# A change to a kernel

A Trainium2 kernel in Tile. Each change is traced through the code before it is run; then its result is given, and at the end why.

## The inputs

From the reference program:

~~~python
D_MODEL = 1024
BATCH = 1
SEQ = 512
DEPTH = 2
CTX_LEN = 256
GRID_W = 64
D_MIX = D_MODEL
HEAD_DIM = 64
ATTN_HEADS = D_MIX // 2 // HEAD_DIM
ATTN_KV_HEADS = ATTN_HEADS // 4
ATTN_GROUP = ATTN_HEADS // ATTN_KV_HEADS
WINDOW = 128
ATTN_BLOCK = 128
ROPE_BASE = 10000.0
ROPE_AXIS_DIM = HEAD_DIM // 2
M_HEADS = D_MIX // 4 // HEAD_DIM
M_WIDTH = M_HEADS * HEAD_DIM
M_CHUNK = 64
G_HEADS = D_MIX // 4 // HEAD_DIM
G_WIDTH = G_HEADS * HEAD_DIM
G_CHUNK = 64
GLA_RANK = 16
GLA_TAU = 16.0
D_FF = 4 * D_MODEL
EPS = 1e-6
IN_SPLITS = (ATTN_HEADS * HEAD_DIM, ATTN_KV_HEADS * HEAD_DIM, ATTN_KV_HEADS * HEAD_DIM,
             M_WIDTH, M_WIDTH, M_WIDTH, M_WIDTH, 2 * M_HEADS, 2 * M_HEADS,
             G_WIDTH, G_WIDTH, G_WIDTH, G_WIDTH, 2 * GLA_RANK)
IN_COLS = sum(IN_SPLITS)
kernel_name = 'hymba_style_flow_backbone'
F32 = jnp.float32
_drawn_inputs = setup_inputs
def setup_inputs(seed: int = 0) -> dict:
    key = jax.random.key(seed)
    ks = jax.random.split(key, 20)
    def nrm(k, shape, scale):
        return jax.random.normal(k, shape, F32) * scale
    return {
        'x': nrm(ks[0], (BATCH, SEQ, D_MODEL), 1.0),
        'c': nrm(ks[1], (BATCH, D_MODEL), 1.0),
        'ctx': nrm(ks[2], (BATCH, CTX_LEN, D_MODEL), 1.0),
        'c_ctx': nrm(ks[3], (D_MODEL,), 1.0),
        'w_ada': nrm(ks[4], (DEPTH, D_MODEL, 6 * D_MODEL), 0.5 * D_MODEL ** -0.5),
        'b_ada': nrm(ks[5], (DEPTH, 6 * D_MODEL), 0.02),
        'norm1_g': 1.0 + nrm(ks[6], (DEPTH, D_MODEL), 0.05),
        'norm2_g': 1.0 + nrm(ks[7], (DEPTH, D_MODEL), 0.05),
        'w_in': nrm(ks[8], (DEPTH, D_MODEL, IN_COLS), D_MODEL ** -0.5),
        'attn_sink': nrm(ks[9], (DEPTH, ATTN_HEADS), 0.5),
        'm_i_bias': nrm(ks[10], (DEPTH, 2, M_HEADS), 0.1),
        'm_f_bias': 3.0 + 3.0 * jax.random.uniform(ks[11], (DEPTH, 2, M_HEADS), F32),
        'm_norm_g': 1.0 + nrm(ks[12], (DEPTH, M_WIDTH), 0.05),
        'g_wa2': nrm(ks[13], (DEPTH, 2, GLA_RANK, G_WIDTH), GLA_RANK ** -0.5),
        'g_ba': nrm(ks[14], (DEPTH, 2, G_WIDTH), 0.1),
        'g_norm_g': 1.0 + nrm(ks[15], (DEPTH, G_WIDTH), 0.05),
        'w_out': nrm(ks[16], (DEPTH, D_MIX, D_MODEL), D_MIX ** -0.5),
        'w_mlp1': nrm(ks[17], (DEPTH, D_MODEL, D_FF), D_MODEL ** -0.5),
        'w_mlp2': nrm(ks[18], (DEPTH, D_FF, D_MODEL), D_FF ** -0.5),
        'final_g': 1.0 + nrm(ks[19], (D_MODEL,), 0.05),
    }
def setup_inputs(seed=0):
    import zlib
    import numpy as np
    out = dict(_drawn_inputs(seed))
    spreads = {}
    factors = {'norm1_g': 2.731,
     'attn_sink': 64.0,
     'm_i_bias': 64.0,
     'm_norm_g': 8.0,
     'g_ba': 8.0,
     'g_norm_g': 8.0,
     'norm2_g': 2.782}
    for name, (base, spread) in spreads.items():
        noise = np.random.default_rng([zlib.crc32(name.encode()), seed]).standard_normal(out[name].shape)
        drawn = base * np.exp(spread * noise) if base else spread * noise
        out[name] = __import__('jax').numpy.asarray(drawn.astype(out[name].dtype))
    for name, factor in factors.items():
        out[name] = (out[name] * factor).astype(out[name].dtype)
    return out
~~~

## The kernel

This version passes the check below. Parts that the changes do not touch are left out, as marked.

~~~python
from contextlib import ExitStack
import numpy as np
import concourse.bass as bass
import concourse.tile as tile
from concourse import mybir
from concourse._compat import with_exitstack
F32 = mybir.dt.float32
F32R = mybir.dt.float32r
I32 = mybir.dt.int32
BF16 = mybir.dt.bfloat16
AF = mybir.ActivationFunctionType
ALU = mybir.AluOpType
AX = mybir.AxisListType
PSUM = bass.MemoryType.PSUM
DRAM = bass.MemoryType.DRAM
P = 128
D = 1024
KD = D // P
DEPTH = 2
NCTX = 256
NLAT = 512
T = NCTX + NLAT
NT = T // P
DFF = 4096
HD = 64
EPS = 1e-6
NEG = -1.0e30
CH = 512
GRID_W = 64
W_COLS = {"n1": [(640, 128), (1792, 40), (2832, 32)], "ak": [(512, 128)], "aq0": [(0, 256)], "aq1": [(256, 256)],
          "mk": [(1024, 256)], "mv": [(1280, 256)], "mq": [(768, 256)], "gk": [(2064, 256)], "gv": [(2320, 256)],
          "gq": [(1808, 256)], "mo": [(1536, 256)], "gg": [(2576, 256)]}
W_AT, W_SIZE = {}, 0
# ... lines 34 to 36 left out
LAT, CTX = 0, 1
GROUPS = {CTX: (0, NCTX), LAT: (NCTX, T)}
ORDER = {0: [0, 1, 2, 3, 4, 5], 1: [1, 0, 5, 4, 3, 2]}
NST = 4
NQ = 2
HIP = 3000
NDR = 4
# ... lines 44 to 55 left out
    inv = (10000.0 ** (-np.arange(0, 32, 2, dtype=np.float32) / np.float32(32))).astype(np.float32)
    tok = np.arange(NLAT)
    row = (tok // GRID_W).astype(np.float32)
    col = (tok % GRID_W).astype(np.float32)
    cos = np.zeros((P, NLAT), np.float32)
    sin = np.zeros((P, NLAT), np.float32)
    for p in range(P):
        d = p % HD
        ang = ((row if d < 32 else col) * inv[d % 16]).astype(np.float32)
        cos[p] = np.cos(ang)
        sin[p] = np.sin(ang) * (-1.0 if (d % 32) < 16 else 1.0)
    bam = np.ones((P, 1), np.float32)
    bam[97] = 0.0
    a = [("ident", ident)]
    b = [("mprev", np.where(r >= s, 0.0, NEG)), ("mnext", np.where(r <= s, 0.0, NEG)),
         ("tf", tf), ("tb", tb), ("gf", gf), ("gb", gb), ("gmf", gmf), ("cm", cm), ("cmt", cmt), ("cos", cos), ("sin", sin)]
    def pack(items):
        at, o = {}, 0
        for n, v in items:
            at[n] = (o, v.shape[1])
            o += v.shape[1]
        return at, np.ascontiguousarray(np.concatenate([v for _, v in items], 1).astype(np.float32))
    return pack(a), pack(b)
(AAT, ACONST), (BAT, BCONST) = shape_constants()
class Cols:
    def __init__(self, t, off):
        self.t, self.off = t, off
    def __getitem__(self, key):
        return self.t[key[0], key[1].start - self.off:key[1].stop - self.off]
@with_exitstack
def hybrid_backbone(ctx: ExitStack, tc: tile.TileContext, aconst, front, xt, w_ada, w_in, w_out, w_mlp1, w_mlp2, head_bias,
                    head_gain, decay_w, final_g, bconst, out):
    nc = tc.nc
    V, S, G, TE = nc.vector, nc.scalar, nc.gpsimd, nc.tensor
    dma = nc.sync.dma_start
    S.preload_act_table_set("natural_log_exp_and_others")
    def sbpool(name, bufs=1, **kw):
        return tc.tile_pool(name=name, bufs=bufs, reuse_waits="tile", **kw)
    cp = ctx.enter_context(sbpool("cp"))
    hp = ctx.enter_context(sbpool("hp"))
    wp = ctx.enter_context(sbpool("wp", 2))
    stg = ctx.enter_context(sbpool("stg"))
    pp = ctx.enter_context(tc.tile_pool(name="pp", bufs=1, space=PSUM))
    dp = ctx.enter_context(tc.tile_pool(name="dp", bufs=1, space=DRAM))
    def ps_g(n=512):
        return pp.tile([P, n], F32, tag="g", name="psg", bufs=2)
    def st1(shape, name, dt=F32):
        return stg.tile(shape, dt, tag="st", name=name, bufs=NST)
    def nc1(shape, name, dt=F32):
        return stg.tile(shape, dt, tag="nc", name=name, bufs=4)
    def nx1(shape, name):
        return stg.tile(shape, F32, tag="nx", name=name, bufs=4)
    def pspool(name):
        return tc.tile_pool(name=name, bufs=1, space=PSUM, reuse_waits="tile")
    ps0 = ExitStack()
    pm0 = ps0.enter_context(pspool("pm0"))
    def ps_m(shape):
        return pm0.tile(shape, F32, tag="m", name="psm", bufs=2)
    def ps_m3(shape):
        return pm0.tile(shape, F32, tag="m3", name="psm", bufs=3)
    side_psum = {"pool": pm0}
    def ps_n(n=512):
        return side_psum["pool"].tile([P, n], F32, tag="n", name="psn", bufs=1)
    gcount = [0]
    def ps_w():
        gcount[0] += 1
        if gcount[0] % 5 > 2:
            return ps_g()
        return side_psum["pool"].tile([P, 512], F32, tag="gx", name="psg", bufs=3)
    def ps_a():
        return side_psum["pool"].tile([P, 512], F32, tag="pada", name="psa", bufs=2)
    ac = cp.tile([P, ACONST.shape[1]], F32, name="ac")
    dma(ac, aconst)
    nb = BAT["tf"][0]
    kc = {}
    def CV(n):
        if n in AAT:
            o, w = AAT[n]
            return ac[:, o:o + w]
        o, w = BAT[n]
        return kc["bk"][:, o - nb:o - nb + w]
    ident = CV("ident")
    cst = cp.tile([P, 1], F32, name="cst")
    V.memset(cst, 1.0)
    one_c = cst
    prms = cp.tile([P, DEPTH * 64], F32, name="pr")
    prm = [prms[:, l * 64:l * 64 + 64] for l in range(DEPTH)]
    sT = cp.tile([P, KD, 32], F32, name="sT")
    V.memset(sT, 0.0)
    mods = [cp.tile([P, 48, 2], F32, name=f"mods{l}") for l in range(DEPTH)]
    amod = [cp.tile([P, 2, KD, 2], F32, name=f"amod{l}") for l in range(DEPTH)]
    last_load = [None]
    def ada_rows(l, n, pool=None, bufs=None, pf=None):
        pb = (pf or ps_g)()
        ps = pb[:, 0:256]
        raws = []
        for h in range(2):
            raws.append((pool or wq["pool"]).tile([P, 4, 256], F32, tag="raw", name="raw", bufs=bufs or wq["raw"]))
            last_load[0] = dma(raws[h], w_ada[l, n, h]).ins
        sb = wp.tile([P, 256], F32, tag="adas", name="adas", bufs=2)
        with tc.high_priority(2 * HIP):
            for h in (1, 0):
                for g in range(4):
                    TE.matmul(ps[32 * g:32 * g + 32, :], lhsT=sT[:, 4 * h + g, :], rhs=raws[h][:, g, :],
                              start=(h == 1), stop=(h == 0))
            pm = ada_turn(pb)
        if pm is not None:
            ada_cols(pm)
        S.copy(sb, ps)
        held.append((l, n, sb))
    held = []
    def ada_turn(pb):
        if not held:
            return None
        pm = pb[:, 256:512].rearrange("p (j r) -> p j r", j=2)
        for j in range(2):
            TE.transpose(pm[:, j, :], held[0][2][:, j * P:(j + 1) * P], ident)
        return pm
    def ada_cols(pm):
        l, n, sb = held.pop(0)
        md = mods[l][:, n * 2:(n + 1) * 2, :]
        V.tensor_reduce(md, pm.rearrange("p j (g c) -> p j c g", g=4)[:, :, 0:2, :], axis=AX.X, op=ALU.add)
        V.tensor_tensor(md, md, prm[l][:, n * 2:(n + 1) * 2].unsqueeze(2).to_broadcast([P, 2, 2]), op=ALU.add)
        if n % 12 in (4, 5, 6, 7):
            w, d0 = n // 12, n % 12 * 2 - 8
            V.scalar_tensor_tensor(amod[l][:, w, d0:d0 + 2], mods[l][:, n * 2:(n + 1) * 2, :], 1.0,
                                   prm[l][:, 48 + 8 * w + d0:50 + 8 * w + d0].unsqueeze(2).to_broadcast([P, 2, 2]),
                                   op0=ALU.add, op1=ALU.mult)
    def ada(l, units, *a):
        for n in units:
            ada_rows(l, n, *a)
    def split(hi, lo, f):
        S.copy(hi, f)
        V.tensor_tensor(lo, f, hi.bitcast(F32), op=ALU.subtract)
    wq = {}
    def open_w(name, raw):
        wq["cm"] = sbpool(name)
        wq["pool"], wq["raw"] = wq["cm"].__enter__(), raw
    open_w("wq0", 3)
    def in_cols(l, name):
        o, n = W_AT[name]
        return lambda k0: w_in[l, o + k0 * P * n:o + (k0 + 4) * P * n].rearrange("(p k f) -> p k f", p=P, k=4)
    def load_w(src, n, order=(0, 4), pool=None):
        his, los = {}, {}
        for k0 in order:
            raw = wq["pool"].tile([P, 4, n], F32, tag="raw", name="raw", bufs=wq["raw"])
            dma(raw, src(k0))
            his[k0] = (pool or wq["pool"]).tile([P, 4, n], F32R, tag="whi", name="whi", bufs=2 if pool else 3)
            los[k0] = (pool or wq["pool"]).tile([P, 4, n], F32R, tag="wlo", name="wlo", bufs=2 if pool else 3)
            split(his[k0], los[k0], raw)
        return (lambda k, a, b: his[k & 4][:, k % 4, a:b]), (lambda k, a, b: los[k & 4][:, k % 4, a:b])
    def mm3(ps, ah, al, bh, bl, ks=range(KD), more=False):
        kw = {"skip_group_check": True} if more else {}
        for k in ks:
            TE.matmul(ps, lhsT=ah(k), rhs=bh(k), start=k == ks[0] and not more, stop=False, **kw)
            TE.matmul(ps, lhsT=ah(k), rhs=bl(k), start=False, stop=False, **kw)
            TE.matmul(ps, lhsT=al(k), rhs=bh(k), start=False, stop=k == ks[-1], **kw)
    H = [hp.tile([P, KD, T], F32R, tag=f"h{n}", name=f"h{n}") for n in "hl"]
    hh = {g: tuple(t[:, :, a:b] for t in H) for g, (a, b) in GROUPS.items()}
    def hx(t0, t1):
        grp = CTX if t0 < NCTX else LAT
        o = GROUPS[grp][0]
        xh, xl = hh[grp]
        return (lambda k: xh[:, k, t0 - o:t1 - o]), (lambda k: xl[:, k, t0 - o:t1 - o])
    ones = cp.tile([P, P], F32, name="ones")
    V.memset(ones, 1.0)
    def newton(v, new):
        y, t = new("nwy"), new("nwt")
        S.activation(y, v, AF.Ln)
        S.activation(y, y, AF.Exp, scale=-0.5)
        S.activation(t, y, AF.Square)
        V.scalar_tensor_tensor(t, t, -0.5, v, op0=ALU.mult, op1=ALU.mult)
        V.scalar_tensor_tensor(y, t, 1.5, y, op0=ALU.add, op1=ALU.mult)
        return y
    def add_square(acc, X, d, t0, t1):
        if d == 0:
            S.activation(acc[:, t0:t1], X[d][:, t0:t1], AF.Square)
            return
        for a in range(t0, t1, 256):
            sq = st1([P, 256], "sq")
            S.activation(sq, X[d][:, a:a + 256], AF.Square)
            V.tensor_tensor(acc[:, a:a + 256], acc[:, a:a + 256], sq, op=ALU.add)
    def norm_rows(acc, t0, t1, new, ps=None):
        if ps is None:
            ps = ps_n(t1 - t0)
            TE.matmul(ps, lhsT=ones, rhs=acc[:, t0:t1], start=True, stop=True)
        v = new("nv")
        V.tensor_scalar(v, ps, 1.0 / D, EPS, op0=ALU.mult, op1=ALU.add)
        return newton(v, new)
    def norm_apply(l, w, X, rs, t0, t1, d, new):
        n = t1 - t0
        grp = CTX if t0 < NCTX else LAT
        o = t0 - GROUPS[grp][0]
        hi, lo = hh[grp]
# ... lines 250 to 261 left out
    def norm_mod(l, w, X, acc, t0, t1):
        rs = norm_rows(acc, t0, t1, lambda nm: nc1([P, t1 - t0], nm))
        for d in range(KD):
            norm_apply(l, w, X, rs, t0, t1, d, nx1)
    todo = []
    def ada_some(n=1):
        for _ in range(min(n, len(todo))):
            ada(*todo.pop(0))
    def proj_T(l, name, ranges, evict, na=0):
        n = W_AT[name][1]
        hi, lo = load_w(in_cols(l, name), n)
        ada_some(na)
        for m in range(n // P):
            for t0, t1 in ranges:
                xh, xl = hx(t0, t1)
                ps = ps_g()[:, :t1 - t0]
                mm3(ps, lambda k: hi(k, m * P, (m + 1) * P), lambda k: lo(k, m * P, (m + 1) * P), xh, xl)
                evict(ps, m, t0, t1)
    def proj_N(l, name, tiles, evict, na=0):
        n = W_AT[name][1]
        hi, lo = load_w(in_cols(l, name), n)
        ada_some(na)
        for t in tiles:
            xh, xl = hx(t * P, (t + 1) * P)
            ps = ps_g()[:, :n]
            mm3(ps, xh, xl, lambda k: hi(k, 0, n), lambda k: lo(k, 0, n))
            evict(ps, t)
    def log_sigmoid(dst, src, a):
        S.activation(a, src, AF.Abs)
        S.activation(a, a, AF.Exp, scale=-1.0)
        S.activation(a, a, AF.Ln, bias=one_c)
        V.scalar_tensor_tensor(dst, src, 0.0, a, op0=ALU.min, op1=ALU.subtract)
    xdram = dp.tile([KD, P, T], F32, name="xdram")
    adram = [dp.tile([4 * P, T], F32, name=f"adram{l}") for l in range(DEPTH)]
    qdram = [dp.tile([4 * P, T], F32, name=f"qdram{l}") for l in range(DEPTH)]
    gndram = [dp.tile([T, 512], F32, name=f"gndram{l}") for l in range(DEPTH)]
    gqdram = [dp.tile([2 * P, T], F32, name=f"gqdram{l}") for l in range(DEPTH)]
    gtdram = [dp.tile([T, 512], F32, name=f"gtdram{l}") for l in range(DEPTH)]
    mrow = [dp.tile([2, 2, 4, T], F32, name=f"mrow{l}") for l in range(DEPTH)]
    bmask = cp.tile([P, 2, P], BF16, name="bmask")
    def silu_rows(pool, cr):
        ce = pool.tile([16, P], F32, tag="ce", name="ce", bufs=1)
        S.activation(ce, cr, AF.Exp, scale=-1.0)
        V.tensor_scalar(ce, ce, 1.0, None, op0=ALU.add)
        V.reciprocal(ce, ce)
        V.tensor_tensor(ce, ce, cr, op=ALU.mult)
        pc = ps_n(16)
        TE.transpose(pc, ce, ident[0:16, 0:16])
        V.tensor_copy(sT[:, :, 0:2].rearrange("p k j -> p j k"), pc.rearrange("p (j k) -> p j k", j=2))
    def param_rows(rows):
        pt = ps_n(P)
        TE.transpose(pt, rows, ident)
        V.tensor_copy(prms, pt)
    xpool = sbpool("xp", side="right")
    xp = xpool.__enter__()
    X = [xp.tile([P, T], F32, tag=f"x{d}", name=f"x{d}") for d in range(KD)]
    acc = xp.tile([P, T], F32, tag="acc", name="acc")
    NW = 200
    RALL = [(NCTX, T), (0, NCTX)]
    R3 = [(NCTX, NCTX + 256), (NCTX + 256, T), (0, NCTX)]
    all_tiles = [2, 3, 4, 5, 0, 1]
    def n1_rows(pss, w, ks):
        hi, lo = w
        for k in ks:
            for i, t in enumerate(all_tiles):
                xh, xl_ = hx(t * P, (t + 1) * P)
                ps = pss[i // 2][:, i % 2, 0:NW]
                for n, (u, v) in enumerate(((xh(k), hi(k, 0, NW)), (xh(k), lo(k, 0, NW)), (xl_(k), hi(k, 0, NW)))):
                    TE.matmul(ps, lhsT=u, rhs=v, start=(k == 0 and n == 0 and i % 2 == 0),
                              stop=(k == KD - 1 and n == 2 and i % 2 == 1), skip_group_check=True)
    with sbpool("xl", 6) as xl:
        fr = xl.tile([P, 2 * P], F32, tag="fr", name="fr", bufs=1)
# ... lines 334 to 339 left out
        for j in range(4):
            pr = [xl.tile([P, T], F32, tag=f"sq{i}", name="sq", bufs=2) for i in range(2)]
# ... lines 342 to 348 left out
        for t0, t1 in RALL:
            rss[t0] = norm_rows(None, t0, t1, lambda nm: xl.tile([P, t1 - t0], F32, tag=f"{nm}{t0}", name=nm, bufs=1),
                                pss[t0])
        def norm_pair(j):
            for d in (2 * j, 2 * j + 1):
                for t0, t1 in RALL:
                    norm_apply(0, 0, X, rss[t0], t0, t1, d, lambda shape, nm: xl.tile(
                        [P, NLAT], F32, tag=nm, name=nm, bufs=3 if nm == "xn" else 2)[:, 0:shape[1]])
        def n1_pair(j):
            n1_rows(n1ps, n1w, (2 * j, 2 * j + 1))
        for j in range(4):
            ada_rows(0, j, xl, 9, lambda: ps_m([P, 512]))
            ada_rows(0, j + 4, xl, 9, lambda: ps_m([P, 512]))
            if j == 0:
                n1w = load_w(in_cols(0, "n1"), NW)
# ... lines 364 to 371 left out
    bias2 = cp.tile([P, DEPTH * 24], F32, name="bias")
    with tc.issue_after(last_load[0]):
        dma(bias2, head_bias.rearrange("(o n) -> o n", o=1).to_broadcast([P, DEPTH * 24]))
        bst = stg.tile([P, nb], F32, tag="st", name="bst", bufs=NST)
        dma(bst, bconst[:, 0:nb])
    V.tensor_copy(bmask.rearrange("p a r -> p (a r)"), bst)
    SHUF = [(i + 16) % 32 for i in range(32)]
    for l in range(DEPTH):
        last = l == DEPTH - 1
        outr = [(NCTX, T)] if last else RALL
        halves = [(NCTX, NCTX + 256), (NCTX + 256, T)] + ([] if last else [(0, NCTX)])
        out_tiles = list(range(2, NT)) if last else list(range(NT))
        gate_tiles = [t for t in all_tiles if t in out_tiles]
        bs = bias2[:, l * 24:l * 24 + 24]
        kcm = ExitStack()
        kp = kcm.enter_context(sbpool(f"kp{l}"))
        bk = kc["bk"] = kp.tile([P, BCONST.shape[1] - nb], F32, name="bk")
        with tc.issue_after(last_load[0]):
            dma(bk, bconst[:, nb:])
        bident = kp.tile([P, P], BF16, name="bident")
        V.tensor_copy(bident, ident)
        BD = kp.tile([P, 2, 2, 2, 2, 65], F32, name="BD")
        glr = kp.tile([P, NT, 32], F32, name="glr")
        nf = kp.tile([P, NT, 8], F32, name="nf")
        NI = kp.tile([P, NT, 64], F32, name="NI")
        NF = kp.tile([P, NT, 64], F32, name="NF")
# ... lines 398 to 402 left out
        vst = a1.tile([P, NT, 2, 2, 64], F32R, tag="vst", name="vst")
        def ev_n1(ps, t):
            V.tensor_tensor(NI[:, t:t + 2, :].rearrange("p t (d e) -> p t d e", d=2)[:, :, :, 0:4],
                            ps[:, :, 128:136].rearrange("p t (d e) -> p t d e", d=2),
                            bs[:, 8:16].rearrange("p (d e) -> p d e", d=2).unsqueeze(1).to_broadcast([P, 2, 2, 4]), op=ALU.add)
            V.tensor_tensor(nf[:, t:t + 2, :], ps[:, :, 136:144], bs[:, 16:24].unsqueeze(1).to_broadcast([P, 2, 8]), op=ALU.add)
            S.copy(glr[:, t:t + 2, :], ps[:, :, NW - 32:NW])
            split(vst[:, t:t + 2, :, 0, :], vst[:, t:t + 2, :, 1, :], ps[:, :, 0:128].rearrange("p t (k e) -> p t k e", k=2))
        if l:
            n1w = load_w(in_cols(l, "n1"), NW)
            n1ps = []
            for i, t in enumerate(all_tiles):
# ... lines 415 to 418 left out
                for k in range(KD):
                    for n, (u, v) in enumerate(((xh(k), n1w[0](k, 0, NW)), (xh(k), n1w[1](k, 0, NW)), (xl_(k), n1w[0](k, 0, NW)))):
                        TE.matmul(ps, lhsT=u, rhs=v, start=(k == 0 and n == 0 and i % 2 == 0),
                                  stop=(k == KD - 1 and n == 2 and i % 2 == 1), skip_group_check=True)
                if i % 2:
                    ev_n1(n1ps[-1], t - 1)
        else:
            for i in range(3):
                ev_n1(n1ps[i], all_tiles[2 * i])
        with tc.issue_after(last_load[0]):
            for d in range(KD):
                t0 = NCTX if last else 0
                dma(xdram[d, :, t0:T], X[d][:, t0:T])
        xpool.__exit__(None, None, None)
        ps0.close()
        todo[:] = [(l, [u]) for u in range(8, 24)]
        mix = ExitStack()
        mcm = ExitStack()
# ... lines 437 to 439 left out
        def m1(shape, name):
            return gp.tile(shape, F32, tag="m1", name=name, bufs=6)
        def m3(shape, name):
            return mp.tile(shape, F32, tag="m3", name=name, bufs=6)
        def m2(shape, name):
            return gp.tile(shape, F32, tag="m2", name=name, bufs=4)
        def g1(shape, name):
            return gp.tile(shape, F32, tag="g1", name=name, bufs=2)
        def g3(shape, name):
            return gp.tile(shape, F32, tag="g3", name=name, bufs=2)
        def g2(shape, name):
            return gp.tile(shape, F32, tag="g2", name=name, bufs=4)
        def small(pool, shape, name, bufs=2):
            return pool.tile(shape, F32, tag=name, name=name, bufs=bufs)
        def pm1(shape):
            return pq.tile(shape, F32, tag="mg1", name="psm", bufs=1)
        def pm2(shape):
            return pq.tile(shape, F32, tag="mg2", name="psm", bufs=2)
        def pg1(shape):
            return pq.tile(shape, F32, tag="gg1", name="psl", bufs=1)
        def pg2(shape):
            return pq.tile(shape, F32, tag="gg2", name="psl", bufs=2)
        bc = mp.tile([P, 512], F32, tag="bc", name="bc")
        dma(bc, head_gain[l].rearrange("(o n) -> o n", o=1).to_broadcast([P, 512]))
        def rope(raw, scale, o):
            sw = st1([P, 256], "sw")
            V.stream_shuffle(sw, raw, SHUF)
            V.scalar_tensor_tensor(sw, sw, scale, CV("sin")[:, o:o + 256], op0=ALU.mult, op1=ALU.mult)
            V.scalar_tensor_tensor(raw, raw, scale, CV("cos")[:, o:o + 256], op0=ALU.mult, op1=ALU.mult)
            G.tensor_tensor(raw, raw, sw, op=ALU.add)
        kst = [[a1.tile([P, T], F32R, tag="kst", name="kst", bufs=4) for _ in range(2)] for _ in range(2)]
        def pair_split(raw, n, dst0, dst1):
            S.copy(dst0[0:64], raw[0:64])
            V.tensor_tensor(dst0[64:128], raw[0:64], dst0[0:64].bitcast(F32), op=ALU.subtract)
            S.copy(dst1[64:128], raw[64:128])
            V.tensor_tensor(dst1[0:64], raw[64:128], dst1[64:128].bitcast(F32), op=ALU.subtract)
        def ev_k(ps, m, t0, t1):
            n = t1 - t0
            raw = st1([P, 256], "rin")[:, 0:n]
            S.copy(raw, ps)
            if t0 >= NCTX:
                rope(raw, 1.0, t0 - NCTX)
            pair_split(raw, n, kst[0][0][:, t0:t1], kst[1][1][:, t0:t1])
            S.copy(kst[0][1][64:128, t0:t1], raw[0:64])
            V.tensor_tensor(kst[0][1][0:64, t0:t1], raw[0:64], kst[0][0][0:64, t0:t1].bitcast(F32), op=ALU.subtract)
            S.copy(kst[1][0][0:64, t0:t1], raw[64:128])
            V.tensor_tensor(kst[1][0][64:128, t0:t1], raw[64:128], kst[1][1][64:128, t0:t1].bitcast(F32),
                            op=ALU.subtract)
        def ev_q(base):
            def f(ps, m, t0, t1):
                raw = st1([P, 256], "rin")[:, 0:t1 - t0]
                if t0 >= NCTX:
                    S.copy(raw, ps)
                    rope(raw, 0.125, t0 - NCTX)
                else:
                    S.activation(raw, ps, AF.Copy, scale=0.125)
                dma(qdram[l][(base + m) * P:(base + m + 1) * P, t0:t1], raw)
            return f
        GL = mp.tile([P, NT, 512], F32, tag="GL", name="GL")
# ... lines 499 to 510 left out
        def ps_s():
            return pa_.tile([P, 2 * 2 * P], F32, tag="psc", name="psc", bufs=3)
        proj_T(l, "ak", R3, ev_k, 0)
        with tc.high_priority(HIP):
# ... lines 515 to 517 left out
            RC, RB, RM, RW = [m3([64, NT, P], n) for n in ("RC", "RB", "RM", "RW")]
# ... lines 519 to 530 left out
            MP = small(mp, [64, NT], "MP", 1)
            ML = small(mp, [64, NT], "ML", 1)
# ... lines 533 to 552 left out
        for t0 in range(0, NT, 2):
# ... lines 554 to 571 left out
        with tc.high_priority(HIP):
            def a_load(pr):
                qr = a2.tile([P, T], F32, tag="qr", name="qr")
                t0 = NCTX if last else 0
                dma(qr[:, t0:T], qdram[l][pr * P:(pr + 1) * P, t0:T])
                qst = [a2.tile([P, T], F32R, tag="qst", name="qst", bufs=NQ) for _ in range(2)]
                pair_split(qr[:, t0:T], T - t0, qst[0][:, t0:T], qst[1][:, t0:T])
                return qst
            def a_scores(pr, t, qst):
# ... lines 581 to 589 left out
                pc = pa_.tile([P, 2, 2 * P], F32, tag="psc", name="psc", bufs=3)
                sc = []
                for i in range(2):
                    q = qst[i][:, t * P:(t + 1) * P]
                    for b in range(2):
                        TE.matmul(pc[:, i, :], lhsT=q, rhs=kst[kv][b][:, 0:NCTX], start=(b == 0 and i == 0),
                                  stop=(b == 1 and i == 1), skip_group_check=True)
                V.tensor_reduce(mx[:, :, 0], pc, axis=AX.X, op=ALU.max)
                for i in range(2 if nl else 0):
                    q = qst[i][:, t * P:(t + 1) * P]
                    ps = pa_.tile([P, nl * P], F32, tag="psc", name="psc", bufs=3)
# ... lines 601 to 611 left out
                pm = [a2.tile([P, 2, 2 * P], F32, tag="Pmc", name="Pm", bufs=2)]
                for i in range(2):
                    S.activation(pm[0][:, i, :], pc[:, i, :], AF.Exp, bias=nm[:, i:i + 1], accum_out=sm[:, i, 0:1])
                if nl:
                    pm.append(a2.tile([P, 2, 3 * P], F32, tag="Pml", name="Pm", bufs=2)[:, :, 0:nl * P])
# ... lines 617 to 627 left out
            def a_values(pr, t, pm, a, nl):
                parts = [(0, 2, 0)] + ([(1, nl, a)] if nl else [])
                po = pa_.tile([P, 2 * P], F32, tag="pso", name="pso", bufs=1)
                for w, n, j0 in parts:
                    tg = "PTc" if w == 0 else "PTl"
                    PTh = a2.tile([P, 2 + w, 2, P], F32R, tag=tg, name="PTh", bufs=2)[:, 0:n]
                    PTl = a2.tile([P, 2 + w, 2, P], F32R, tag=tg, name="PTl", bufs=2)[:, 0:n]
                    for i in range(2):
                        pt = pa_.tile([P, n, P], F32, tag="ptr", name="ptr", bufs=2)
# ... lines 637 to 639 left out
                    for j in range(n):
                        lv = vst[:, j0 + j, pr // 2].rearrange("p a e -> p (a e)")
                        TE.matmul(po, lhsT=lv, rhs=PTh[:, j].rearrange("p a r -> p (a r)"),
                                  start=(w == 0 and j == 0), stop=False, skip_group_check=True)
                        TE.matmul(po, lhsT=lv, rhs=PTl[:, j].rearrange("p a r -> p (a r)"),
                                  start=False, stop=(w == len(parts) - 1 and j == n - 1), skip_group_check=True)
                ob = a2.tile([64, 256], F32, tag="ob", name="ob", bufs=2)
                S.copy(ob, po[64:128])
                oa = a2.tile([P, P], F32, tag="oa", name="oa", bufs=2)
# ... lines 649 to 668 left out
        mv = mp.tile([P, NT, 4, 65], F32, tag="mv", name="mv")
# ... lines 670 to 675 left out
        with tc.high_priority(HIP):
            def cols_of(R, dst, func):
                pt = ps_g()[:, 0:384].rearrange("p (t e) -> p t e", t=NT)
                for t in range(NT):
                    TE.transpose(pt[:, t, :], R[0:64, t, :], ident[0:64, 0:64])
                S.activation(dst, pt.rearrange("p t (d e) -> p t d e", d=2)[:, :, :, 0:4], func)
            CN = small(mp, [P, NT, 2, 4], "CN", 1)
            WS = small(mp, [P, NT, 2, 4], "WS", 1)
            FL = small(mp, [P, NT, 2, 4], "FL", 1)
# ... lines 685 to 689 left out
            SO = small(mp, [P, 2, 2, NT], "SO", 1)
# ... lines 691 to 696 left out
        def to_gn(o):
            def f(ps, t):
                g = st1([P, 256], "gn")
                S.copy(g, ps)
                dma(gndram[l][t * P:(t + 1) * P, o:o + 256], g)
            return f
        def ev_gq(ps, m, t0, t1):
            g = st1([P, 256], "gqo")[:, 0:t1 - t0]
            S.activation(g, ps, AF.Copy, scale=0.125)
            dma(gqdram[l][m * P:(m + 1) * P, t0:t1], g)
# ... lines 707 to 709 left out
        def gates(name, w, goff, silu):
            def ev(ps, t):
                x, g = st1([P, 256], "gate"), nc1([P, 256], "gls")
                S.copy(x, ps)
                log_sigmoid(g, x, g)
                S.activation(g, g, AF.Exp)
                if silu:
                    V.tensor_tensor(g, g, x, op=ALU.mult)
                G.tensor_tensor(g, g, bc[:, goff:goff + 256], op=ALU.mult)
                dma(gtdram[l][t * P:(t + 1) * P, w * 256:w * 256 + 256], g)
            proj_N(l, name, gate_tiles, ev, 1)
# ... lines 721 to 726 left out
        for t0, t1 in halves:
            grp = CTX if t0 < NCTX else LAT
            o = t0 - GROUPS[grp][0]
            for i in range(4):
# ... lines 731 to 733 left out
        for mp2 in range(4):
            hi, lo = load_w(lambda k0: w_out[l, mp2, k0 // 4], 256, order=(0,))
            for m in (2 * mp2, 2 * mp2 + 1):
                ada_some(int(m in (3,7)))
                for t0, t1 in halves:
                    c, grp = m % 2 * P, CTX if t0 < NCTX else LAT
                    xc = st1([P, t1 - t0], "xc")
                    dma(xc, xdram[m, :, t0:t1])
# ... lines 742 to 748 left out
        def gated(t, hv):
            g, v = g3([P, 8, 64], "g"), small(gp, [P, 8], "hvv")
            dma(g.rearrange("p h e -> p (h e)"), gtdram[l][t * P:(t + 1) * P, :])
            G.tensor_tensor(g, g, hv, op=ALU.mult)
            for w in (0, 4):
                sq = nc1([P, 256], "gsq").rearrange("p (h e) -> p h e", h=4)
                S.activation(sq, hv[:, w:w + 4, :], AF.Square)
                V.tensor_reduce(v[:, w:w + 4], sq, axis=AX.X, op=ALU.add)
            V.tensor_scalar(v, v, 1.0 / HD, EPS, op0=ALU.mult, op1=ALU.add)
            y = newton(v, lambda nm: small(gp, [P, 8], nm))
            V.tensor_tensor(g, g, y.unsqueeze(2).to_broadcast([P, 8, 64]), op=ALU.mult)
            return t, g
        def gated_T(t, g):
            pt = pg1([P, 4, P])
            for q in range(4):
                TE.transpose(pt[:, q, :], g[:, 2 * q:2 * q + 2, :].rearrange("p h e -> p (h e)"), ident)
            grp = CTX if t < 2 else LAT
            o = t * P - GROUPS[grp][0]
            split(hh[grp][0][:, 4:8, o:o + P], hh[grp][1][:, 4:8, o:o + P], pt)
        with tc.high_priority(HIP):
            def m_update(d, t, prev, tn):
# ... lines 770 to 777 left out
                new = Cs[d, tn] = gp.tile([P, 2, 65], F32, tag=f"C{d}", name="C", bufs=NT - 1 if d else 2)
# ... lines 779 to 787 left out
            def spread(d, t):
                for hf in range(2 if t in out_tiles else 0):
                    sl = slice(64 * hf, 64 * hf + 64)
                    S.copy(BD[sl, d, t % 2, :, hf, :], Cs[d, t][sl])
            def m_weights(t):
# ... lines 793 to 803 left out
                for d in range(2):
# ... lines 805 to 810 left out
                    E = m2([P, 2, 2, P], "E")
# ... lines 812 to 817 left out
            def m_carry(t, d):
                Wb = m1([P, 2, P], "Wb")
                for hf in range(2):
                    src = mrow[l][1, d].rearrange("(q a) (t r) -> a t q r", a=2, r=P)[hf, t:t + 1]
                    dma(Wb[64 * hf:64 * hf + 64], src.to_broadcast([64, 2, P]))
                for q in range(2):
                    G.tensor_tensor(Wb[:, q, :], Wb[:, q, :], mq[q][:, t * P:(t + 1) * P], op=ALU.mult)
                if d == 1:
                    spread(1, t)
                return Wb
            def m_out(t, Es, Ws):
                hvs[t] = gp.tile([P, 8, 64], F32, tag="hv", name="hv", bufs=2)
                hv = hvs[t][:, 0:4, :]
                for d in range(2):
# ... lines 832 to 837 left out
                    for h in range(4):
                        TE.matmul(po[:, h, :], lhsT=Es[d][:, h % 2, h // 2, :], rhs=mv[:, t, h, :],
                                  start=(first and h == 0), stop=(h == 3), skip_group_check=True)
                    rd = small(mp, [P, 4], "rd")
                    S.activation(rd, po[:, :, 64], AF.Abs)
# ... lines 843 to 867 left out
            Sb = gp.tile([P, 2, 2, 2, 64], F32, name="Sb")
            G.memset(Sb, 0.0)
            Sall = gp.tile([P, NT, 2, 64], F32, tag="Sall", name="Sall")
            def gla_kT(gkv):
                pk = pg2([P, 2, P])
                for q in range(2):
                    TE.transpose(pk[:, q, :], gkv[:, 0, q * P:(q + 1) * P], ident)
                return pk
            def gla_load(t, want):
                gkv = gp.tile([P, 3, 256], F32, tag="gkv", name="gkv", bufs=2)
                dma(gkv[:, 0:2, :], gndram[l][t * P:(t + 1) * P, :].rearrange("p (a e) -> p a e", a=2))
                if want:
                    dma(gkv[:, 2, :].rearrange("p (q r) -> p q r", q=2),
                        gqdram[l][:, t * P:(t + 1) * P].rearrange("(q p) r -> p q r", p=P))
                return gkv
            def gla_cum(t, d):
                pb = pg1([P, 2, 129])
                for q in range(2):
                    TE.matmul(pb[:, q, :], lhsT=GL[:, t, d * 256 + q * P:d * 256 + (q + 1) * P],
                              rhs=CV("gf" if d == 0 else "gb"), start=True, stop=True, skip_group_check=True)
                return pb
# ... lines 889 to 916 left out
            def gla_back(t):
                gkv = gla_load(t, False)
                return (gkv,) + gla_keys(t, 1, gkv, True)
# ... lines 920 to 936 left out
            def g_stream():
# ... lines 938 to 940 left out
                    cur = nx
                    if j + 1 < NT - 1:
                        nx = gla_back(tn)
                    gla_next(*cur, Sall[:, t] if j else None, Sall[:, tn])
                    yield
                Sf, late = None, []
                nx = gla_front(0)
                for t in range(NT):
                    want = t in out_tiles
                    gkv, qd, kd, me, nk = nx
                    nxt = None
                    if t < NT - 1:
                        nxt = small(gp, [P, 2, 64], "Sf")
                        gla_next(gkv, *nk, Sf, nxt)
                    if want:
                        V.tensor_tensor(kd, kd, gla_kT(gkv).unsqueeze(1).to_broadcast([P, 2, 2, P]), op=ALU.mult)
                        for q in range(2):
                            G.tensor_tensor(qd[:, :, q, :], qd[:, :, q, :],
                                            gkv[:, 2, q * P:(q + 1) * P].unsqueeze(1).to_broadcast([P, 2, P]), op=ALU.mult)
                        A = gp.tile([P, 2, 2, P], F32, tag="A", name="A")
                        pa = [pg2([P, 2, 2, P]) for _ in range(2)]
                        for d in range(2):
                            for q in range(2):
                                for hf in range(2):
                                    sl = slice(64 * hf, 64 * hf + 64)
                                    TE.matmul(pa[hf][:, d, q, :], lhsT=kd[sl, d, q, :], rhs=qd[sl, d, q, :],
                                              start=True, stop=True, skip_group_check=True)
                        mb = [P, 2, P]
                        for hf in range(2):
                            V.tensor_tensor(A[:, hf], pa[hf][:, 0], CV("gmf").unsqueeze(1).to_broadcast(mb), op=ALU.mult)
                            V.copy_predicated(A[:, hf], CV("cm").bitcast(I32).unsqueeze(1).to_broadcast(mb), pa[hf][:, 1])
                    if t + 1 < NT:
                        nx = gla_front(t + 1)
                    for item in late:
                        gated_T(*item)
                    late = []
                    if want:
                        po = pg2([P, 4, 64])
                        first = True
                        for d in range(2):
                            if t == ORDER[d][0]:
                                continue
                            prev = Sf if d == 0 else Sall[:, t]
                            for hf in range(2):
                                sl = slice(64 * hf, 64 * hf + 64)
                                V.tensor_tensor(Sb[sl, d, :, hf, :], prev[sl],
                                                me[sl, d, :, 0:1].to_broadcast([64, 2, 64]), op=ALU.mult)
                            for q in range(2):
                                TE.matmul(po[:, 2 * q:2 * q + 2, :], lhsT=qd[:, d, q, :], rhs=Sb[:, d, q],
                                          start=first, stop=False, skip_group_check=True)
                                first = False
                        for h in range(4):
                            TE.matmul(po[:, h, :], lhsT=A[:, h % 2, h // 2, :],
                                      rhs=gkv[:, 1, h * 64:(h + 1) * 64],
                                      start=False, stop=(h == 3), skip_group_check=True)
                        S.copy(hvs[t][:, 4:8, :], po)
                        late.append(gated(t, hvs[t]))
                    Sf = nxt
                    yield
                for item in late:
                    gated_T(*item)
            streams = [m_stream(), g_stream()]
            while streams:
                streams = [st for st in streams if next(st, streams) is None]
        gcm.close()
        kcm.close()
        mcm.close()
        mix.close()
        ps0 = ExitStack()
        side_psum["pool"] = ps0.enter_context(pspool(f"px{l}"))
        xpool = sbpool(f"xp{l}", side="right")
        xp = xpool.__enter__()
        t0 = NCTX if last else 0
        X = [Cols(xp.tile([P, T - t0], F32, tag=f"x{d}", name=f"x{d}"), t0) for d in range(KD)]
        acc = Cols(xp.tile([P, T - t0], F32, tag="acc", name="acc"), t0)
        for d in range(KD):
            dma(X[d][:, t0:T], xdram[d, :, t0:T])
        def resid(ps, kind, m, t0, t1, sqp):
            grp = CTX if t0 < NCTX else LAT
            V.scalar_tensor_tensor(X[m][:, t0:t1], ps, mods[l][:, kind + m, grp:grp + 1], X[m][:, t0:t1],
                                   op0=ALU.mult, op1=ALU.add)
            if sqp is not None:
                add_square(acc, X, m, t0, t1)
        def ordered(ms, final):
            if not final:
                return [(m, r) for m in ms for r in outr]
            rr = halves[2:] + halves[:2] if final == 2 else halves
            return [(m, r) for r in rr for m in ms]
        def pieces(load, wx):
            for m2 in range(2):
                yield [load(m2, None)], [2 * m2, 2 * m2 + 1]
            yield [load(2, None), load(3, wx)], [4, 5, 6, 7]
        def ada_one(pool=None):
            if todo:
                ada(*todo.pop(0), pool, pool and 2, ps_a)
                if not todo or len(todo) == 8 and not last:
                    ada_cols(ada_turn(ps_a()))
        with sbpool(f"ol{l}", 2, side="right") as ol:
            todo += [] if last else [(l + 1, [u]) for u in range(8)]
            for ws, ms in pieces(lambda m2, wx: load_w(lambda k0: w_out[l, m2, k0 // 4], 256, (4,), wx), ol):
                for m, (t0, t1) in ordered(ms, {0: 2, 4: 1}.get(ms[0], 0)):
                    if (m, t0) in ((0, NCTX), (1, NCTX), (2, NCTX), (3, NCTX), (5, NCTX)):
                        ada_one(ol)
                    (hi, lo), c = ws[(m - ms[0]) // 2], m % 2 * P
                    xh, xl_ = hx(t0, t1)
                    ps = ps_w()[:, :t1 - t0]
                    mm3(ps, lambda k: hi(k, c, c + P), lambda k: lo(k, c, c + P), xh, xl_, range(4, 8))
                    resid(ps, 16, m, t0, t1, ol)
                    if m == KD - 1:
                        norm_mod(l, 1, X, acc, t0, t1)
        fos = {}
        def final_tiles(t0, t1, part):
            if not part:
                fos["g"] = fn.tile([P, D], F32, name="fg")
                fos["one"] = fn.tile([P, 1], F32, name="fones")
                dma(fos["g"], final_g.rearrange("(o n) -> o n", o=1).to_broadcast([P, D]))
                V.memset(fos["one"], 1.0)
            for t in range(t0 // P, t1 // P):
                if not part:
                    fos[t] = fn.tile([P, D], F32, tag="fo", name="fo", bufs=4)
                else:
                    pv = ps_n()[:, 0:1]
                    TE.matmul(pv, lhsT=acc[:, t * P:(t + 1) * P], rhs=fos["one"], start=True, stop=True)
                    v = fn.tile([P, 1], F32, tag="fv", name="fv", bufs=2)
                    V.tensor_scalar(v, pv, 1.0 / D, EPS, op0=ALU.mult, op1=ALU.add)
                    y = newton(v, lambda nm: fn.tile([P, 1], F32, tag=nm, name=nm, bufs=2))
                ot = fos[t]
                ps = ps_a().rearrange("p (d t) -> p d t", d=4)
                for dd in range(4):
                    TE.transpose(ps[:, dd, :], X[4 * part + dd][:, t * P:(t + 1) * P], ident)
                pf = ps.rearrange("p d t -> p (d t)")
                if not part:
                    V.tensor_tensor(ot[:, 0:512], pf, fos["g"][:, 0:512], op=ALU.mult)
                else:
                    S.activation(ot[:, 0:512], ot[:, 0:512], AF.Copy, scale=y)
                    dma(out[0, (t - 2) * P:(t - 1) * P, 0:512], ot[:, 0:512])
                    V.scalar_tensor_tensor(ot[:, 512:], pf, y, fos["g"][:, 512:], op0=ALU.mult, op1=ALU.mult)
                    dma(out[0, (t - 2) * P:(t - 1) * P, 512:], ot[:, 512:])
        ut0 = NCTX if last else 0
        n2 = (T - ut0) // 2
        b0, b1 = slice(ut0, ut0 + n2), slice(ut0 + n2, T)
        wq["cm"].__exit__(None, None, None)
        tqm = ExitStack()
        if not last:
            tq = tqm.enter_context(sbpool(f"tq{l}"))
        open_w(f"wm{l}", 6 if last else 4)
        def blk(f):
            hi, lo = [wq["pool"].tile([P, 4, P], F32R, tag=f"wb{n}", name=nm, bufs=8 if last else 6) for n, nm in ((0, "whi"), (1, "wlo"))]
            split(hi, lo, f)
            return hi, lo
        def load_p(src):
            raw = wq["pool"].tile([P, 4, 256], F32, tag="raw", name="raw", bufs=wq["raw"])
            dma(raw, src)
            return raw
        def load_2(c0):
            return [load_p(w_mlp1[l, c0 // 256, i]) for i in range(2)]
        def f32(a):
            return a.bitcast(F32)
        with sbpool(f"u{l}") as up:
            if last:
                tq = tqm.enter_context(sbpool(f"tq{l}"))
            tmp = lambda nm: tq.tile([P, n2], F32, tag="tmp", name=nm, bufs=10 if last else 5)
            Tq = [[tq.tile([P, 4, n2], F32R, tag=f"t{i}{n}", name=f"t{i}{n}") for n in "hl"] for i in (1, 2, 3)]
            hv4 = [t.rearrange("p (j two) t -> p two j t", two=2) for t in H]
            B11, B21, B12, B22 = [[h[:, o, :, b] for h in hv4] for b in (b0, b1) for o in (0, 1)]
            Tq.append(B12)
            def token_sums(j):
                (e1h, e1l), (o1h, o1l), (e2h, e2l), (o2h, o2l) = [[f32(h[:, j, :]) for h in B] for B in (B11, B21, B12, B22)]
                t1, t2, t3, t4, y = [tmp(n) for n in ("t1", "t2", "t3", "t4", "ty")]
                G.tensor_tensor(t1, e2h, e1h, op=ALU.subtract)
                V.tensor_tensor(y, e2l, e1l, op=ALU.subtract)
                V.tensor_tensor(t1, t1, y, op=ALU.add)
                split(Tq[0][0][:, j, :], Tq[0][1][:, j, :], t1)
                G.tensor_tensor(t3, o2h, e2h, op=ALU.subtract)
                V.tensor_tensor(y, o2l, e2l, op=ALU.subtract)
                V.tensor_tensor(t3, t3, y, op=ALU.add)
                split(Tq[2][0][:, j, :], Tq[2][1][:, j, :], t3)
                V.tensor_tensor(t2, o2h, t1, op=ALU.subtract)
                V.tensor_tensor(t2, t2, o2l, op=ALU.add)
                split(Tq[1][0][:, j, :], Tq[1][1][:, j, :], t2)
                V.tensor_tensor(t4, o1h, t2, op=ALU.subtract)
                V.tensor_tensor(t4, t4, o1l, op=ALU.add)
                split(Tq[3][0][:, j, :], Tq[3][1][:, j, :], t4)
            def squared_relu(c, uh, ul):
                n = c.shape[-1]
                r, u = [tq.tile([P, n], F32, tag="ru", name=nm, bufs=6 if last else 3) for nm in "ru"]
                S.activation(r, c, AF.Relu)
                S.activation(uh, r, AF.Square)
                G.tensor_tensor(u, r, r, op=ALU.mult)
                V.tensor_tensor(ul, u, f32(uh), op=ALU.subtract)
            def u_tiles():
                return [[up.tile([P, T - ut0], F32R, tag=f"u{n}", name=f"u{n}", bufs=CH // P) for n in "hl"] for _ in range(2)]
            def mlp1_plain(c0, final):
                us, raws = u_tiles(), load_2(c0)
                w = {(i, m): blk(raws[i][:, :, m * P:(m + 1) * P]) for i in range(2) for m in range(2)}
                for m, (t0, t1) in ordered(range(2), final):
                    xh, xl_ = hx(t0, t1)
                    ps = ps_w()[:, :t1 - t0]
                    mm3(ps, lambda k: w[k % 2, m][0][:, k // 2, :], lambda k: w[k % 2, m][1][:, k // 2, :], xh, xl_)
                    squared_relu(ps, *[t[:, t0 - ut0:t1 - ut0] for t in us[m]])
                return us
            def mlp1(c0):
                us, (r1, r2) = u_tiles(), load_2(c0)
                a11, a21, a12, a22 = [r[:, :, m * P:(m + 1) * P] for r in (r1, r2) for m in range(2)]
                def mul(ps, w, b, more=False):
                    mm3(ps, lambda k: w[0][:, k, :], lambda k: w[1][:, k, :], lambda k: b[0][:, k, :], lambda k: b[1][:, k, :],
                        range(4), more)
                def ev(c, m, i):
                    squared_relu(c, *[t[:, i * n2:(i + 1) * n2] for t in us[m]])
# ... lines 1150 to 1160 left out
                W = ps_w()[:, :n2]
# ... lines 1162 to 1178 left out
            for ch in range(DFF // CH):
# ... lines 1180 to 1182 left out
                for m2 in range(CH // 256):
                    ada_one()
                    c0 = ch * CH + m2 * 256
                    uu += mlp1(c0) if ch else mlp1_plain(c0, m2 == 0)
                for m2 in range(4):
                    if not fin and m2 == 1:
                        ada_one()
                    raw = load_p(w_mlp2[l, ch, m2])
                    ws = {2 * m2 + i: blk(raw[:, :, i * P:(i + 1) * P]) for i in range(2)}
                    if fin and m2 == 2:
                        keep = ws
                        continue
                    if fin and m2 == 3:
                        ws.update(keep)
                    for m, (t0, t1) in ordered(sorted(ws), len(ws) == 4):
                        hi, lo = ws[m]
                        ps = ps_w()[:, :t1 - t0]
                        mm3(ps, lambda k: hi[:, k, :], lambda k: lo[:, k, :], lambda k: uu[k][0][:, t0 - ut0:t1 - ut0],
                            lambda k: uu[k][1][:, t0 - ut0:t1 - ut0], range(4))
                        resid(ps, 40, m, t0, t1, True if fin else None)
                        if fin and m == KD - 1:
                            if last:
                                final_tiles(t0, t1, 1)
                            else:
                                norm_mod(l + 1, 0, X, acc, t0, t1)
                    if ch == 0:
                        token_sums(m2)
                    if fin and last and m2 == 1:
                        tqm.close()
                        fn = uts.enter_context(sbpool("fin"))
                        final_tiles(NCTX, T, 0)
                uts.close()
        wq["cm"].__exit__(None, None, None)
        tqm.close()
        if not last:
            open_w(f"wq{l + 1}", 3)
    xpool.__exit__(None, None, None)
    ps0.close()
def row_tiles(w):
    return w.reshape(-1, P, w.shape[-1]).transpose(1, 0, 2)
def lay_out(x, c, ctx, c_ctx, w_ada, b_ada, norm1_g, norm2_g, w_in, attn_sink, m_i_bias, m_f_bias, m_norm_g, g_wa2,
            g_ba, g_norm_g, w_out, w_mlp1, w_mlp2, final_g):
    L = range(DEPTH)
# ... lines 1226 to 1229 left out
    def cols_in_tiles(w, n):
        return w.reshape(DEPTH, 2, 4, P, -1, n).transpose(0, 4, 1, 3, 2, 5)
    def in_pieces(w):
        out = []
        for cols in W_COLS.values():
            m = np.concatenate([w[:, o:o + n] for o, n in cols], 1)
            out += [row_tiles(m[h:h + D // 2]).reshape(-1) for h in (0, D // 2)]
        return np.concatenate(out)
# ... lines 1238 to 1258 left out
def kernel(**inputs):
# ... lines 1260 to 1263 left out
    for name, a in lay_out(**{n: np.asarray(a) for n, a in inputs.items()}).items():
        a = np.ascontiguousarray(a)
        arrays[f"in_{name}_dram"] = a
        args.append(nc.dram_tensor(f"in_{name}_dram", a.shape, mybir.dt.from_np(a.dtype), kind="ExternalInput").ap())
    args.append(nc.dram_tensor("out_0_dram", (1, NLAT, D), F32, kind="ExternalOutput").ap())
    with tile.TileContext(nc, schedule_with_timeline_sim=True) as tc:
        hybrid_backbone(tc, *args)
    r = _run(nc, [arrays], core_ids=[0])
    return r.results[0]["out_0_dram"]
~~~

## The check

Each version is built for the chip and then run in the instruction-level simulator with its race detector on. The run must end, and the outputs must be finite and agree with the reference within bounds. A version can fail by a data race, a semaphore race, a deadlock, NaN or inf, wrong values, a read of memory that it has not written, or a refusal by the build. The simulator fills memory that was never written with NaN and refuses most reads of bytes that still belong to an earlier tile. Tile gives a tile its slot at its first write; tiles of one tag take their slots in the order in which the code first writes them, while other ready work may be reordered; a deadlock over slots is found when the kernel is built. The race detector takes semaphore waits and drains, with what follows from them, as order. Queue order serves between TensorE's matmuls and transposes, except in the row-tile case below; on another engine it does not order a compute instruction's write after an earlier compute instruction's read, whatever the distance. It also counts as data races, when nothing orders them, two engines on one PSUM bank and 32-partition quadrant, reads included; two matmuls from different row tiles of one tiling mode into one bank and quadrant; and two Pool instructions in which different Q7 cores both read or both write the same 16 partitions, the cores being counted from each operand's start partition. A wait on an engine's compute instruction covers its earlier compute instructions. Most reads of SBUF or PSUM bytes last written under another tensor's name are refused, padding included.

## Change 1, to the kernel above

~~~diff
--- before.py
+++ after.py
@@ -145,7 +145,7 @@
     mods = [cp.tile([P, 48, 2], F32, name=f"mods{l}") for l in range(DEPTH)]
     amod = [cp.tile([P, 2, KD, 2], F32, name=f"amod{l}") for l in range(DEPTH)]
     last_load = [None]
-    def ada_rows(l, n, pool=None, bufs=None, pf=None):
+    def ada_rows(l, n, pool=None, bufs=None, pf=None, prio=2 * HIP):
         pb = (pf or ps_g)()
         ps = pb[:, 0:256]
         raws = []
@@ -153,7 +153,7 @@
             raws.append((pool or wq["pool"]).tile([P, 4, 256], F32, tag="raw", name="raw", bufs=bufs or wq["raw"]))
             last_load[0] = dma(raws[h], w_ada[l, n, h]).ins
         sb = wp.tile([P, 256], F32, tag="adas", name="adas", bufs=2)
-        with tc.high_priority(2 * HIP):
+        with tc.high_priority(prio):
             for h in (1, 0):
                 for g in range(4):
                     TE.matmul(ps[32 * g:32 * g + 32, :], lhsT=sT[:, 4 * h + g, :], rhs=raws[h][:, g, :],
@@ -1030,16 +1030,16 @@
             for m2 in range(2):
                 yield [load(m2, None)], [2 * m2, 2 * m2 + 1]
             yield [load(2, None), load(3, wx)], [4, 5, 6, 7]
-        def ada_one(pool=None):
+        def ada_one(pool=None, prio=2 * HIP):
             if todo:
-                ada(*todo.pop(0), pool, pool and 2, ps_a)
+                ada(*todo.pop(0), pool, pool and 2, ps_a, prio)
                 if not todo or len(todo) == 8 and not last:
                     ada_cols(ada_turn(ps_a()))
         with sbpool(f"ol{l}", 2, side="right") as ol:
             todo += [] if last else [(l + 1, [u]) for u in range(8)]
             for ws, ms in pieces(lambda m2, wx: load_w(lambda k0: w_out[l, m2, k0 // 4], 256, (4,), wx), ol):
                 for m, (t0, t1) in ordered(ms, {0: 2, 4: 1}.get(ms[0], 0)):
-                    if (m, t0) in ((0, NCTX), (1, NCTX), (2, NCTX), (3, NCTX), (5, NCTX)):
+                    if len(todo) > (4 if last else 12) and t0 == NCTX:
                         ada_one(ol)
                     (hi, lo), c = ws[(m - ms[0]) // 2], m % 2 * P
                     xh, xl_ = hx(t0, t1)
@@ -1048,6 +1048,8 @@
                     resid(ps, 16, m, t0, t1, ol)
                     if m == KD - 1:
                         norm_mod(l, 1, X, acc, t0, t1)
+            for _ in range(4 if last else 4):
+                ada_one(ol, 0)
         fos = {}
         def final_tiles(t0, t1, part):
             if not part:
~~~

### Trace

1. The diff in order.
   - `ada_rows` gains `prio=2 * HIP`, and `tc.high_priority(prio)` replaces the constant. It covers the matmuls into `ps` (`pada` tag when `pf` is `ps_a`) and the transposes of `ada_turn`.
   - `ada_one` gains `prio` and passes it last to `ada`.
   - The call condition in the `ol` loop changes from five (m, NCTX) pairs to `len(todo) > (4 if last else 12) and t0 == NCTX`.
   - Four calls `ada_one(ol, 0)` follow the `ws, ms` loop, still inside `ol`. Tags touched: `raw` in `ol` (2 slots), `adas` (2), `pada` (2).

2. Arguments. `ada(*todo.pop(0), pool, pool and 2, ps_a, prio)` unpacks as l, units, then `*a` = (pool, 2, ps_a, prio), and `ada_rows(l, n, *a)` places them as pool, bufs, pf, prio. The MLP's `ada_one()` gives None, None, ps_a, 6000, so it behaves as before. Priority changes scheduling only; the data dependencies stay.

3. Slots. Is there a deadlock over `raw` in `ol`? Each unit writes two `raw` tiles and its eight matmuls read both; the next unit reuses them. `sb` is held at most until the next unit's `ada_turn` transposes it, so two `adas` slots hold the previous and the current unit. No cycle shows in the printed lines, and the trailing calls add no tag and no size.

4. What does each unit provide, and when? Unit n's `ada_rows` ends with `held.append((l, n, sb))`. Its columns of `mods` and `amod` are written only by `ada_cols`, which pops `held[0]`. In the printed lines that runs in the next unit's `ada_rows`, or in the flush under `if not todo or len(todo) == 8 and not last`. So columns lag by one unit.

5. Unit numbers. `todo[:]` starts as units 8 to 23. Units 16 to 19 satisfy `n % 12 in (4, 5, 6, 7)` with w = 1, and write `amod[l][:, 1, d0:d0 + 2]`. For n = 19, d0 = 7 * 2 - 8 = 6, so d = 6 and 7. Units 20 to 23 give mods 40 to 47, the gate read by `resid(ps, 40, ...)`.

6. How many entries remain at `ol`? Some `na` arguments are in omitted lines. Consumers seen are the two `gates` (1 each, their calls left out) and the printed `ada_some(int(m in (3,7)))` (2 in all). The old code made five calls before the first `norm_mod`, the last at m = 5. For unit 19's columns to exist there, unit 20 must have run by then, so at most 8 own entries remained. Exactly 8 makes the fifth call unit 20, which fits five calls.

7. Layer 0 by hand with 8 own entries: `todo` is 8 + 8 = 16. `ordered` gives t0 == NCTX once per m.
   - m = 0: 16 > 12, unit 16; 15 left.
   - m = 1: unit 17; 14 left.
   - m = 2: unit 18; 13 left.
   - m = 3: unit 19, whose `ada_rows` pops unit 18; 12 left.
   - m = 4 to 7: 12 > 12 is false, no call.
   `held` now contains unit 19, and the flush needs length 8, so it did not fire.

8. Is unit 19 turned into columns before it is read? At m = 7, `if m == KD - 1: norm_mod(l, 1, X, acc, t0, t1)` is traced inside the loop, for all three ranges. The first call that would pop unit 19 is the trailing `ada_one(ol, 0)` for unit 20, traced after the loop. Thus `norm_apply` for d = 6, 7 precedes the write of `amod[0][:, 1, 6:8]`. Its body is partly left out, but `amod` has no other place of use, and its w index matches `norm_apply(l, w, ...)`. Tile orders by traced accesses, so the later write waits behind the read; high priority cannot carry it ahead.

9. Does another count rescue it? For own entries from 4 to 12, the condition stops with unit 20 next and unit 19 held (or stops earlier still if eight calls do not suffice). Only 3 or fewer would rescue it, needing at least nine more omitted consumers, and five old call sites would then be odd. Layer 1 stops at 4 in the same way.

10. What do the bytes hold? `amod` lies in `cp`, opened first and never closed, so no earlier tile owned those bytes. Columns 6 and 7 of w = 1 for layer 0 have no earlier writer: units 4 to 7 write w = 0. The fill is NaN, so the scale of d = 6, 7 is NaN and enters `hh`, then every MLP matmul.

11. Weighing. Arguments and slots close. The removed unit-20 call ahead of `norm_mod` was what flushed unit 19; without it the read meets never-written bytes on every schedule. Since the fill is NaN and no other tile's bytes are involved, the forecast is NaN met on the way; a report as an unwritten read is the close alternative.

Verdict before the run: it produces NaN or inf (chance of passing: 5 in 100).

### Result

The version read memory that it had not written, or went out of bounds.

~~~text
RuntimeError: Attempt to read data for sbuf tensor amod0_85 (id: 12) accessed memory that's uninitialized
~~~

## Trying a fix

Step 8 found this fault, with step 10 naming the bytes. The message's `amod0_85` is layer 0's `amod`, read while unit 19 is still in `held`; 85 and id 12 only identify the tensor. The repair must pop `held` before the first `norm_mod`, leaving units 20 to 23 trailing.

~~~diff
--- before.py
+++ after.py
@@ -1048,4 +1048,6 @@
                     resid(ps, 16, m, t0, t1, ol)
                     if m == KD - 1:
+                        if held:
+                            ada_cols(ada_turn(ps_a()))
                         norm_mod(l, 1, X, acc, t0, t1)
             for _ in range(4 if last else 4):
~~~

The flush writes columns 6 and 7 before `norm_apply` reads them, in both layers, and empties `held`, so it happens once. Unit 20 then gets None from `ada_turn`, which `ada_rows` accepts; unit 23 still flushes at 8 entries or at none. The added `pada` tile follows an existing pattern and frees unit 19's `adas` slot. The remaining risks are a slot order in `pada` and left-out lines that change the count, both small. Chance of passing: 88 in 100.

The patched version passed the check.

The run confirms that popping `held` before `norm_mod` removes the refusal and that the outputs agree in the simulator; the patched version was not run on a chip. The patch cures the fault: columns 6 and 7 now have a writer ahead of their reader. It keeps the change's call condition and its four trailing calls, and gives up only one extra `pada` tile per layer.

## Why change 1 failed

The rule comes from `ada_rows`: it only appends a unit to `held`, and the columns are written when the next unit runs or at a flush. A producer with this lag has to be followed by one more unit, or by a flush, before the first reader in the code.

Before the change the call at `(5, NCTX)` was unit 20 if exactly eight own units remained, and it finished unit 19 ahead of m = 7; with fewer left, an earlier call did.

A chip would be harmed: the code uses scale values not yet computed (not run).

The trace in hindsight. The cause was reached, but the forecast outcome was not: it named NaN, and the run refused the read of `amod0` itself. Steps 4, 5, 7 and 8 decided it: the one-unit lag, d0 = 6 for unit 19, the stop at 12, and the later call traced after the loop.

Step 11 is false in "the forecast is NaN met on the way": the unwritten read is met first, and no other tile's bytes are needed for that refusal. Step 10 is false in the same way where it lets the NaN scale enter `hh` and the MLP matmuls: the run stopped at the read.

Step 6's count of eight and step 8's use of `amod` inside `norm_apply` rested on left-out lines; the message shows that `amod0` was read before it was written, but does not name the reader. The patched version, which adds only the flush ahead of `norm_mod`, passed and so bears out step 8.

To carry over. When a change moves calls of a producer that finishes each unit only at the next call, count to the unit after the last one needed, and check that it, or a flush, is traced before the first reader.
